# A change to a kernel

A Trainium2 kernel in Tile. Each change is traced through the code before it is run; then its result is given, and at the end why.

## The inputs

From the reference program:

~~~python
D_MODEL = 2048
BATCH = 1
SEQ = 256
DEPTH = 1
N_SUB = 3
D_FF = 5632
POOL_WINDOWS = (2, 4, 8, 16)
POOL_GROUPS = len(POOL_WINDOWS)
POOL_GROUP_W = D_MODEL // 8
POOL_W = POOL_GROUPS * POOL_GROUP_W
HEAD_DIM = 64
N_HEADS = 16
N_KV_HEADS = 2
GQA_GROUP = N_HEADS // N_KV_HEADS
WINDOW = 128
BLK = 128
NUM_BUCKETS = 32
MAX_EXACT = NUM_BUCKETS // 2
REL_MAX_DIST = 128
EPS = 1e-6
NEG_INF = -1e30
IN_SPLITS = (POOL_W, N_HEADS * HEAD_DIM, N_KV_HEADS * HEAD_DIM, N_KV_HEADS * HEAD_DIM, D_MODEL, D_MODEL)
IN_W = sum(IN_SPLITS)
kernel_name = "hybrid_pool_swa_gated_macaron_block"
_drawn_inputs = setup_inputs
def setup_inputs(seed: int = 0) -> dict:
    key = jax.random.key(seed)
    ks = jax.random.split(key, 24)
    L = DEPTH
    def dense(k, shape, fan_in):
        return jax.random.normal(k, shape, jnp.float32) * (fan_in ** -0.5)
    def gain(k, shape, s=0.05):
        return 1.0 + s * jax.random.normal(k, shape, jnp.float32)
    return {
        "x": jax.random.normal(ks[0], (BATCH, SEQ, D_MODEL), jnp.float32),
        "c": jax.random.normal(ks[1], (BATCH, D_MODEL), jnp.float32),
        "w_ada": dense(ks[2], (L, D_MODEL, 3 * N_SUB * D_MODEL), D_MODEL),
        "b_ada": 0.02 * jax.random.normal(ks[3], (L, 3 * N_SUB * D_MODEL), jnp.float32),
        "g_ffn1": gain(ks[4], (L, D_MODEL)),
        "w_ffn1_gu": dense(ks[5], (L, D_MODEL, 2 * D_FF), D_MODEL),
        "w_ffn1_down": dense(ks[6], (L, D_FF, D_MODEL), D_FF),
        "g_mix": gain(ks[7], (L, D_MODEL)),
        "w_in": dense(ks[8], (L, D_MODEL, IN_W), D_MODEL),
        "pool_mix": dense(ks[9], (L, POOL_GROUPS, POOL_GROUP_W, POOL_GROUP_W), POOL_GROUP_W),
        "pool_scale": gain(ks[10], (L, POOL_W), 0.1),
        "w_pool_up": dense(ks[11], (L, POOL_W, D_MODEL), POOL_W),
        "q_gain": gain(ks[12], (L, HEAD_DIM)),
        "k_gain": gain(ks[13], (L, HEAD_DIM)),
        "sinks": jax.random.normal(ks[14], (L, N_HEADS), jnp.float32),
        "rel_bias": 0.5 * jax.random.normal(ks[15], (NUM_BUCKETS, N_HEADS), jnp.float32),
        "w_attn_up": dense(ks[16], (L, N_HEADS * HEAD_DIM, D_MODEL), N_HEADS * HEAD_DIM),
        "w_o": dense(ks[17], (L, D_MODEL, D_MODEL), D_MODEL),
        "g_ffn2": gain(ks[18], (L, D_MODEL)),
        "w_ffn2_gu": dense(ks[19], (L, D_MODEL, 2 * D_FF), D_MODEL),
        "w_ffn2_down": dense(ks[20], (L, D_FF, D_MODEL), D_FF),
    }
def setup_inputs(seed=0):
    import zlib
    import numpy as np
    out = dict(_drawn_inputs(seed))
    spreads = {}
    factors = {'g_ffn1': 2.735,
     'g_mix': 3.112,
     'q_gain': 8.0,
     'k_gain': 8.0,
     'sinks': 21.376,
     'g_ffn2': 3.079}
    for name, (base, spread) in spreads.items():
        noise = np.random.default_rng([zlib.crc32(name.encode()), seed]).standard_normal(out[name].shape)
        drawn = base * np.exp(spread * noise) if base else spread * noise
        out[name] = __import__('jax').numpy.asarray(drawn.astype(out[name].dtype))
    for name, factor in factors.items():
        out[name] = (out[name] * factor).astype(out[name].dtype)
    return out
~~~

## The kernel

This version passes the check below. Parts that the changes do not touch are left out, as marked.

~~~python
# ... lines 1 to 3 stand in the diff
from concourse import mybir
from concourse._compat import with_exitstack
from concourse.masks import make_identity
F32 = mybir.dt.float32
F32R = mybir.dt.float32r
BF16 = mybir.dt.bfloat16
AF = mybir.ActivationFunctionType
ALU = mybir.AluOpType
AX = mybir.AxisListType
P = 128
D = 2048
S = 256
T = S // P
DFF = 5632
KD = D // P
KF = DFF // P
NH, NKV, HD = 16, 2, 64
POOL_WINDOWS = (2, 4, 8, 16)
PW = 1024
GW = 256
EPS = 1e-6
NEG = -1e30
CW = 512
SW = 1024
NB = 32
TOE = 384
RAW = 6
# ... lines 31 to 36 stand in the diff
                w_o, g_ffn2, w_ffn2_gu, w_ffn2_down, pool_w, onehot, out):
    nc = tc.nc
    pool = lambda name, bufs=1, **kw: ctx.enter_context(tc.tile_pool(name=name, bufs=bufs, **kw))
    const = pool("const")
    sb = pool("sb")
    ps = pool("ps", space=bass.MemoryType.PSUM)
    dram = pool("dram", space=bass.MemoryType.DRAM)
    uid = [0]
    def nm(s):
        uid[0] += 1
# ... lines 47 to 58 stand in the diff
    nc.gpsimd.memset(ones_f, 1.0)
    ones = const.tile([P, P], F32R, name="ones")
    nc.vector.tensor_copy(ones, ones_f)
    x_sb = const.tile([P, T, D], F32, name="x_sb")
    KG, KB = 3 * KD + PW // P, 6 * KD
    gcol = const.tile([P, KG], F32, name="gcol")
# ... lines 65 to 70 stand in the diff
    def acc_sum(b, a):
        w = a.shape[1]
        hi = t_([P, w], "t2", T2, F32R)
        lo = t_([P, w], "t2", T2, F32R)
        nc.scalar.copy(hi, a)
        nc.vector.tensor_tensor(lo, a, hi.bitcast(F32), ALU.subtract)
        nc.tensor.matmul(b, ones, hi, start=True, stop=False)
        nc.tensor.matmul(b, ones, lo, start=False, stop=True)
    def mod_col(j, b, c0):
        k, n = c0 // P, b.shape[1] // P
        d = t_([P, n, P], "t2", T2)
        nc.vector.tensor_tensor(d, b.rearrange("p (a q) -> p a q", a=n),
                                ident.unsqueeze(1).to_broadcast([P, n, P]), ALU.mult)
        m = mcol[:, j, k:k + n]
        nc.vector.tensor_reduce(m, d, AX.X, ALU.add)
        i, o = j // 3, j % 3
        bc = bcol[:, (2 * i + o) * KD + k:(2 * i + o) * KD + k + n]
        if o == 0:
            nc.vector.tensor_tensor(m, m, bc, ALU.add)
        else:
            nc.vector.scalar_tensor_tensor(out=m, in0=m, scalar=1.0, in1=bc, op0=ALU.add, op1=ALU.add)
            nc.vector.tensor_tensor(m, m, gcol[:, i * KD + k:i * KD + k + n], ALU.mult)
    def ada_item(j, c0, i, a):
        if i == 0:
            a.append(t_([P, SW], "acc", 2))
# ... lines 96 to 98 left out
        raw = t_([P, 2, SW], "raw", RAW)
        nc.sync.dma_start(raw, ada_v[:, 2 * i:2 * i + 2, j * D + c0:j * D + c0 + SW])
        for k in range(2):
            sc = cs[:, 2 * i + k:2 * i + k + 1]
            if i == k == 0 and j % 3 != 2:
                nc.vector.tensor_scalar_mul(a[0], raw[:, k, :], sc)
            else:
                nc.vector.scalar_tensor_tensor(out=a[0], in0=raw[:, k, :], scalar=sc, in1=a[0],
                                               op0=ALU.mult, op1=ALU.add)
        if i < 7:
            return
        for o in range(0, SW, CW):
            b = bank()
            acc_sum(b, a[0][:, o:o + CW])
            if j % 3 == 2:
                if j not in gates:
                    gates[j] = t_([P, D], "gate", 1)
                nc.scalar.activation(gates[j][:, c0 + o:c0 + o + CW], b, AF.Copy, scale=1.0 if j == 5 else 0.5)
            else:
                mod_col(j, b, c0 + o)
    side, sidec = [], [0, 0]
    def ada_side(js, rate):
        sidec[:] = [0, rate]
        for j, c0 in js:
            a = []
            side.extend(lambda j=j, c0=c0, i=i, a=a: ada_item(j, c0, i, a) for i in range(8))
# ... lines 125 to 141 stand in the diff
            c0, cw = self.cols
            raw = t_([P, n, cw], "raw", RAW)
            nc.sync.dma_start(raw, self.w[k0 * P:(k0 + n) * P, c0:c0 + cw].rearrange("(k p) n -> p k n", p=P))
            return raw
        def prep(self, k, raw_k, extra=False, fine=False):
            c0, cw = self.cols
            if extra:
                wx = t_([P, 2, cw], "sg", 1, F32R)
                wh, wl = wx[:, 0, :], wx[:, 1, :]
            else:
                wh = t_([P, cw], "wh", 3, F32R)
                wl = t_([P, cw], "wl", 3, F32R)
            nc.scalar.copy(wh, raw_k)
            step = CW if fine else cw
            for o in range(0, cw, step):
                e = slice(o, o + step)
                nc.vector.tensor_tensor(wl[:, e], raw_k[:, e], wh[:, e].bitcast(F32), ALU.subtract)
            return k, wh, wl, self.stat(k)
        def mm(self, item, t, chunks=None, k0=0, k1=None):
            k, wh, wl, (hi, lo) = item
            if self.banks is None:
                self.take()
            first, last = k == k0, k == (self.nk if k1 is None else k1) - 1
            sl = slice(t * P, (t + 1) * P)
            ch = [(i, slice(*self.chunks[i])) for i in range(len(self.chunks))]
            ch = [(i, slice(o.start, o.start + o.stop)) for i, o in ch if chunks is None or i in chunks]
            for i, o in ch:
                nc.tensor.matmul(self.banks[t][i], hi[:, sl], wh[:, o], start=first, stop=False)
            for i, o in ch:
# ... lines 171 to 176 stand in the diff
                self.mm(item, t, None, k0, k1)
    def run(s, hooks=None, k0=0, k1=None):
        grp = min(2 * SW // s.cols[1], 4)
        k1 = s.nk if k1 is None else k1
        for ka in range(k0, k1, grp):
            n = min(grp, k1 - ka)
            raw = s.load(ka, n)
            for k in range(n):
                s.step(ka + k, raw[:, k, :])
                if hooks and (ka + k) in hooks:
                    hooks[ka + k]()
            sidec[0] += sidec[1]
            while side and sidec[0] >= 1:
                sidec[0] -= 1
                side.pop(0)()
        return s.banks
    def pair_T(src, f0, dst_fn):
        b = bank()
        for f in range(2):
            for t in range(T):
                nc.tensor.transpose(b[:, (2 * f + t) * P:(2 * f + t + 1) * P], src(t, f0 + f), ident)
        dst_fn(f0, b)
    ssq = const.tile([P, T, 5], F32, name="ssq")
    nc.gpsimd.memset(ssq, 2 * EPS)
    st = const.tile([P, 8, T], F32, name="st")
    def sumsq(t, n):
        junk = t_([P, CW], "junk", 1, BF16)
        nc.scalar.activation(junk, x_sb[:, t, n * CW:(n + 1) * CW], AF.Square, scale=(D / 2) ** -0.5,
                             accum_out=ssq[:, t, n:n + 1])
    def rsqrt2(v2, s0, r0, a):
        nc.scalar.activation(s0, v2, AF.Sqrt, scale=0.5)
        nc.vector.reciprocal(r0, s0)
        if v2.shape[1] == 1:
            nc.vector.scalar_tensor_tensor(out=a, in0=v2, scalar=r0, in1=r0, op0=ALU.mult, op1=ALU.mult)
        else:
            nc.vector.tensor_tensor(a, r0, r0, ALU.mult)
            nc.vector.tensor_tensor(a, a, v2, ALU.mult)
        nc.vector.tensor_scalar(a, a, -0.25, 1.5, ALU.mult, ALU.add)
    def rstd(t):
        v2, s0, r0, a = (st[:, i, t:t + 1] for i in range(4))
        nc.vector.tensor_reduce(v2, ssq[:, t, :], AX.X, ALU.add)
        rsqrt2(v2, s0, r0, a)
    def scaled(n, t):
        xn = t_([P, CW], "t2", T2)
# ... lines 221 to 228 left out
    def h_mod(b, n, t, jb, hh, hl, fine=False, fs=range(4)):
# ... lines 230 to 232 left out
        for f, k in ks:
            g_, b_, src = mcol[:, jb + 1, k:k + 1], mcol[:, jb, k:k + 1], b[:, f * P:(f + 1) * P]
# ... lines 235 to 249 left out
    def split_stat(src, kept=None):
        cache = {}
        def halves(hi, lo, k, n):
            nc.scalar.copy(hi, src[:, k:k + n, :])
            nc.vector.tensor_tensor(lo, src[:, k:k + n, :], hi.bitcast(F32), ALU.subtract)
            return hi, lo
        def stat(k):
            ka = k - k % 2
            c = cache if kept is None or not 4 <= k < 4 + KD else kept[2]
            if ka not in c:
                n = min(2, src.shape[1] - ka)
                if c is cache:
                    hl_ = [t_([P, 2, S], tag, 2, F32R)[:, :n, :] for tag in ("sh", "sl")]
                else:
                    hl_ = [a[:, ka - 4:ka - 2, :] for a in kept[:2]]
                c[ka] = halves(*hl_, ka, n)
            hi, lo = c[ka]
            return hi[:, k - ka, :], lo[:, k - ka, :]
        return stat
    def residual(banks, c0, jgate, after, toks=range(T), chunks=range(2)):
        for t in toks:
            for i in chunks:
                cs_ = slice(c0 + i * CW, c0 + (i + 1) * CW)
                y = t_([P, CW], "t2", T2)
                nc.vector.tensor_tensor(y, banks[t][i], gates[jgate][:, cs_], ALU.mult)
                nc.vector.tensor_tensor(x_sb[:, t, cs_], x_sb[:, t, cs_], y, ALU.add)
                after(t, (c0 + i * CW) // CW)
    def sqrt_table():
        nc.scalar.activation(st[:, 6, 0:1], ssq[:, 1, 1:2], AF.Sqrt)
    def tail(s, c0, jgate, after):
        items = []
        for ka in range(s.nk - TAIL, s.nk, 2):
            raw = s.load(ka, 2)
# ... lines 283 to 295 left out
    def transition(s, c0, jgate, jb, nxt):
        tl = tail(s, c0, jgate, sumsq)
        next(tl)
        rstd(0)
        xn = scaled(0, 0)
        next(tl)
        hh, hl = new_h()
        h_mod(h_T(xn), 0, 0, jb, hh, hl, True)
        n = nxt(lambda k: (hh[:, k, :], hl[:, k, :]))
        items = []
        for ka in range(0, TAIL, 2):
            raw = n.load(ka, 2)
            for k in range(2):
                items.append(n.prep(ka + k, raw[:, k, :], extra=len(items) == TAIL - 1, fine=True))
            if ka == 0:
                next(tl, None)
                rstd(1)
                xn = scaled(0, 1)
        for it in items:
            n.mm(it, 0)
        h_mod(h_T(xn), 0, 1, jb, hh, hl, True)
        for t in range(T):
            h_tok(1, t, jb, hh, hl)
        for it in items:
            n.mm(it, 1)
# ... lines 321 to 366 stand in the diff
    c_row = t_([KD, P], "t2", T2)
    nc.sync.dma_start(c_row, c[0].rearrange("(k p) -> k p", p=P))
    for t in range(T):
        nc.sync.dma_start(x_sb[:, t, :], x[0, t * P:(t + 1) * P, :])
    grow = t_([KG, P], "t2", T2)
    for i, g in enumerate((g_ffn1, g_mix, g_ffn2, pool_scale)):
        n = g.shape[1] // P
        nc.gpsimd.dma_start(grow[i * KD:i * KD + n, :], g[0].rearrange("(k p) -> k p", p=P))
    brow = t_([KB, P], "t2", T2)
    for i in range(3):
        nc.gpsimd.dma_start(brow[2 * KD * i:2 * KD * (i + 1), :],
                            b_ada[0, 3 * i * D:(3 * i + 2) * D].rearrange("(k p) -> k p", p=P))
    def ada_load(c0, w, k0):
        nk = SW // w
        raw = t_([P, nk, 2, w], "raw", RAW)
        for j in (1, 0):
            nc.sync.dma_start(raw[:, :, j, :], ada_v[:, k0:k0 + nk, j * D + c0:j * D + c0 + w])
        return raw
    def ada_acc(acc, r, kk, first):
        sc = cs[:, kk:kk + 1]
        if first:
            nc.vector.tensor_scalar_mul(acc, r, sc)
        else:
            nc.vector.scalar_tensor_tensor(out=acc, in0=r, scalar=sc, in1=acc, op0=ALU.mult, op1=ALU.add)
    def ada_col(k, n, j, sums):
        m = mcol[:, j, k:k + n]
        if j == 0:
            nc.vector.tensor_tensor(m, sums, bcol[:, k:k + n], ALU.add)
        else:
# ... lines 396 to 405 stand in the diff
        return b
    def h_pair(b, k):
        h = t_([P, 2, S], "t2", T2)
        for f in range(2):
            nc.scalar.activation(h[:, f, :], b[:, f, :], AF.Identity, scale=mcol[:, 1, k + f:k + f + 1],
                                 bias=mcol[:, 0, k + f:k + f + 1])
        nc.scalar.copy(hh[:, k:k + 2, :], h)
        nc.vector.tensor_tensor(hl[:, k:k + 2, :], h, hh[:, k:k + 2, :].bitcast(F32), ALU.subtract)
    actT = t_([P, KF, S], "big", 1)
    region = lambda a: actT[:, a:a + 8, :].rearrange("p a b -> p (a b)").rearrange("p (t n) -> p t n", t=T)
    part = [region(a) for a in (0, 24, 8, 32, 16)] + [t_([P, T, SW], "gate", 1), t_([P, T, SW], "sg", 1)]
    cols = [(i // 2 * SW + (0 if i % 2 or i == NS - 1 else DFF), SW) for i in range(NS)]
# ... lines 418 to 464 stand in the diff
    bsum = [[bank_at(2 * j + a, (P, 1)) for a in range(2)] for j in range(2)]
    acc0 = t_([P, 2, 2 * P], "acc", 2)
    def first_pe(kk, j):
# ... lines 468 to 568 stand in the diff
    nc.gpsimd.memset(rel[NB:NB + 1, :], NEG)
    nc.sync.dma_start(rel[0:NB, :], rel_bias)
    oh = t_([NB + 1, TOE], "t2", T2)
    nc.sync.dma_start(oh, onehot)
    toe = dram.tile([NH, TOE], F32, name="toe")
    def toeplitz():
        bt = bank((P, TOE))
        nc.tensor.matmul(bt[:NH, :], rel, oh, start=True, stop=True)
        rt = t_([NH, TOE], "t2", T2)
        nc.vector.tensor_copy(rt, bt[:NH, :])
        nc.sync.dma_start(toe, rt)
    toeplitz()
    sink = const.tile([P, NH], F32, name="sink")
# ... lines 582 to 587 left out
    flip = const.tile([P, P], F32, name="flip")
    nc.gpsimd.memset(flip, 0.0)
    nc.gpsimd.affine_select(out=flip, in_=flip, compare_op=ALU.not_equal, fill=1.0, base=-(P - 1),
                            pattern=[[1, P]], channel_multiplier=1)
    def carve(o, *shape):
        n = 1
        for s_ in shape:
# ... lines 595 to 600 left out
    def evac(banks, dst):
        for t in range(T):
            for i, b in enumerate(banks[t]):
                w = b.shape[1]
                nc.scalar.copy(dst[:, t, i * CW:i * CW + w], b)
    b, hh, hl = transition(s, SW, 2, 3, lambda stat: Set(WI, KD, (QO, PW), stat, flip=False))
    big = t_([P, KF * S], "big", 1)
# ... lines 608 to 620 left out
    ada_side([(j, c) for j in (5, 6) for c in (0, SW)] + [(7, SW)], 0.56)
# ... lines 622 to 625 left out
    def qk_norm():
# ... lines 627 to 640 left out
        for a in range(0, 8, 2):
            def dst(f0, b):
                nc.scalar.activation(qT[:, f0:f0 + 2, :].rearrange("p a b -> p (a b)"), b, AF.Copy, scale=gq[:, 0:1])
# ... lines 644 to 659 left out
    def heads(h0):
        l, kv = lg, h0 // 8
        bias = [t_([P, 2, S], "sh", 2) for _ in range(2)]
# ... lines 663 to 689 left out
    def heads_out(h0):
# ... lines 691 to 698 left out
        b0 = bank((P, 2, P))
# ... lines 700 to 737 left out
    for half_ in range(2):
        c0 = half_ * SW
        sa = sig(run(Set(WI, KD, (GA + c0, SW), hstat), hk), sa_)
        yp = run(Set(w_pool_up[0], 8, (c0, SW), split_stat(mixT)))
        for t in range(T):
            for i in range(2):
                a = sa[:, t, i * CW:(i + 1) * CW]
                nc.vector.tensor_tensor(a, yp[t][i], a, ALU.mult)
        sgb = sig(run(Set(WI, KD, (GB + c0, SW), hstat), hk2 if half_ == 0 else None), t_([P, T, SW], "sg", 1))
        ya = run(Set(w_attn_up[0], 8, (c0, SW), split_stat(attnT)))
        for t in range(T):
            for i in range(2):
                a = sgb[:, t, i * CW:(i + 1) * CW]
                nc.vector.tensor_tensor(a, ya[t][i], a, ALU.mult)
                nc.vector.tensor_tensor(a, a, sa[:, t, i * CW:(i + 1) * CW], ALU.add)
        def tr(sgb=sgb, half_=half_):
            def dst(f, b):
                k = half_ * 8 + f
                nc.scalar.copy(mT[:, k:k + 2, :].rearrange("p a b -> p (a b)"), b)
            for f in range(0, 8, 2):
                pair_T(lambda t, f: sgb[:, t, f * P:(f + 1) * P], f, dst)
        hk = {3: tr}
    residual(run(Set(w_o[0], KD, (0, SW), split_stat(mT)), hk), 0, 5, sumsq)
    sqrt_table()
    s = Set(w_o[0], KD, (SW, SW), split_stat(mT))
    run(s, None, 0, KD - TAIL)
    flush()
    ov = out[0].rearrange("(t p) d -> p t d", p=P)
# ... lines 766 to 774 stand in the diff
        'pool_scale', 'w_pool_up', 'q_gain', 'k_gain', 'sinks', 'rel_bias', 'w_attn_up', 'w_o',
        'g_ffn2', 'w_ffn2_gu', 'w_ffn2_down']
_OUTS = [((1, S, D), 'float32')]
def _shape_constants():
    import numpy as np
    pw = np.zeros((4, P, TOE), np.float32)
    for g, w in enumerate(POOL_WINDOWS):
        full = np.zeros((S, S), np.float64)
        for t in range(S):
            lo = max(t + 1 - w, 0)
            full[lo:t + 1, t] = 1.0 / min(t + 1, w)
            full[t, t] -= 1.0
        pw[g, :, 0:S] = full[0:P]
        pw[g, :, S:] = full[P:, P:]
# ... lines 789 to 797 left out
def kernel(**inputs):
# ... lines 799 to 805 left out
    for name in _INS:
        a = _np.ascontiguousarray(inputs[name])
        arrays[f"in_{name}_dram"] = a
        args.append(nc.dram_tensor(f"in_{name}_dram", a.shape, _mybir.dt.from_np(a.dtype), kind="ExternalInput").ap())
    for name, a in zip(("pool_w", "onehot"), _shape_constants()):
        arrays[f"const_{name}_dram"] = a
        args.append(nc.dram_tensor(f"const_{name}_dram", a.shape, _mybir.dt.from_np(a.dtype), kind="ExternalInput").ap())
    for i, (shape, dtype) in enumerate(_OUTS):
        dt = _mybir.dt.from_np(_np.dtype(dtype))
        args.append(nc.dram_tensor(f"out_{i}_dram", shape, dt, kind="ExternalOutput").ap())
# ... lines 816 to 819 left out
~~~

## The check

Each version is built for the chip and then run in the instruction-level simulator with its race detector on. The run must end, and the outputs must be finite and agree with the reference within bounds. A version can fail by a data race, a semaphore race, a deadlock, NaN or inf, wrong values, a read of memory that it has not written, or a refusal by the build. The simulator fills memory that was never written with NaN and refuses most reads of bytes that still belong to an earlier tile. Tile gives a tile its slot at its first write; tiles of one tag take their slots in the order in which the code first writes them, while other ready work may be reordered; a deadlock over slots is found when the kernel is built. The race detector takes semaphore waits and drains, with what follows from them, as order. Queue order serves between TensorE's matmuls and transposes, except in the row-tile case below; on another engine it does not order a compute instruction's write after an earlier compute instruction's read, whatever the distance. It also counts as data races, when nothing orders them, two engines on one PSUM bank and 32-partition quadrant, reads included; two matmuls from different row tiles of one tiling mode into one bank and quadrant; and two Pool instructions in which different Q7 cores both read or both write the same 16 partitions, the cores being counted from each operand's start partition. A wait on an engine's compute instruction covers its earlier compute instructions. Most reads of SBUF or PSUM bytes last written under another tensor's name are refused, padding included.

## Change 1, to the kernel above

~~~diff
--- before.py
+++ after.py
@@ -1,3 +1,4 @@
+from collections import deque
 from contextlib import ExitStack
 import concourse.bass as bass
 import concourse.tile as tile
@@ -31,6 +32,7 @@
 T2 = 3
 TAIL = 4
 NS = 7
+LAG = 2
 @with_exitstack
 def trunk_layer(ctx, tc, x, c, w_ada, b_ada, g_ffn1, w_ffn1_gu, w_ffn1_down, g_mix, w_in,
                 pool_mix, pool_scale, w_pool_up, q_gain, k_gain, sinks, rel_bias, w_attn_up,
@@ -47,12 +49,16 @@
         return f"{s}_{uid[0]}"
     def t_(shape, tag, bufs=1, dt=F32):
         return sb.tile(list(shape), dt, tag=tag, bufs=bufs, name=nm(tag))
-    cur, rr = [0], [0]
+    cur, rr, held = [0], [0], set()
     def bank_at(i, shape):
         return ps.tile(list(shape), F32, tag=f"bank{i}", name=nm("bank"))
     def bank(shape=(P, CW)):
-        rr[0] = (rr[0] + 1) % 4
-        return bank_at((1 - cur[0]) * 4 + rr[0], shape)
+        for _ in range(4):
+            rr[0] = (rr[0] + 1) % 4
+            i = (1 - cur[0]) * 4 + rr[0]
+            if i not in held:
+                return bank_at(i, shape)
+        raise RuntimeError("no bank free in the written order")
     ident = const.tile([P, P], F32, name="ident")
     make_identity(nc, ident)
     ones_f = const.tile([P, P], F32, name="ones_f")
@@ -65,6 +71,24 @@
     bcol = const.tile([P, KB], F32, name="bcol")
     psc = gcol[:, 3 * KD:]
     cs = const.tile([P, KD], F32, name="cs")
+    late, plan, pushed, done = deque(), {}, [0], [0]
+    def turn_():
+        for f in late.popleft():
+            f()
+        for f in plan.pop(done[0], ()):
+            f()
+        done[0] += 1
+    def push(f):
+        late.append([f])
+        pushed[0] += 1
+        while len(late) > LAG:
+            turn_()
+    def drain():
+        while late:
+            turn_()
+    def at(n, f, first=False):
+        fs = plan.setdefault(max(n, done[0]), [])
+        fs.insert(0, f) if first else fs.append(f)
     ada_v = w_ada[0].rearrange("(k p) n -> p k n", p=P)
     mcol = const.tile([P, 9, KD], F32, name="mcol")
     gates = {}
@@ -125,17 +149,63 @@
     def flush():
         while side:
             side.pop(0)()
+    def ada_plan(js, n0, rate):
+        x = [n0]
+        def sums(j, c0, a, n):
+            hl_ = []
+            def halves(o):
+                hi, lo = t_([P, CW], "t2", T2, F32R), t_([P, CW], "t2", T2, F32R)
+                nc.scalar.copy(hi, a[0][:, o:o + CW])
+                nc.vector.tensor_tensor(lo, a[0][:, o:o + CW], hi.bitcast(F32), ALU.subtract)
+                hl_[:] = [hi, lo]
+            def use(o):
+                b = bank()
+                nc.tensor.matmul(b, ones, hl_[0], start=True, stop=False)
+                nc.tensor.matmul(b, ones, hl_[1], start=False, stop=True)
+                if j % 3 == 2:
+                    if j not in gates:
+                        gates[j] = t_([P, D], "gate", 1)
+                    nc.scalar.activation(gates[j][:, c0 + o:c0 + o + CW], b, AF.Copy, scale=1.0 if j == 5 else 0.5)
+                else:
+                    mod_col(j, b, c0 + o)
+            for i in range(2):
+                at(n + 2 * i, lambda i=i: halves(i * CW))
+                at(n + 2 * i + 1, lambda i=i: use(i * CW))
+        for j, c0 in js:
+            a, r = [], []
+            for kk in range(KD):
+                def go(j=j, c0=c0, kk=kk, a=a, r=r):
+                    if kk == 0:
+                        a.append(t_([P, SW], "acc", 2))
+                        if j % 3 == 2:
+                            nc.gpsimd.memset(a[0], 0.0)
+                            nc.sync.dma_start(a[0][0:1, :], b_ada[0:1, j * D + c0:j * D + c0 + SW])
+                    if kk % 2 == 0:
+                        r[:] = [t_([P, 2, SW], "raw", RAW)]
+                        nc.sync.dma_start(r[0], ada_v[:, kk:kk + 2, j * D + c0:j * D + c0 + SW])
+                    sc = cs[:, kk:kk + 1]
+                    if kk == 0 and j % 3 != 2:
+                        nc.vector.tensor_scalar_mul(a[0], r[0][:, 0, :], sc)
+                    else:
+                        nc.vector.scalar_tensor_tensor(out=a[0], in0=r[0][:, kk % 2, :], scalar=sc, in1=a[0],
+                                                       op0=ALU.mult, op1=ALU.add)
+                at(int(x[0]), go)
+                x[0] += 1 / rate
+            sums(j, c0, a, int(x[0]))
     class Set:
         def __init__(self, w, nk, cols, stat, flip=True, late=False):
             self.w, self.nk, self.stat = w, nk, stat
             c0, cw = self.cols = cols
             self.chunks = [(o, min(CW, cw - o)) for o in range(0, cw, CW)]
-            self.flip, self.banks = flip, None
+            self.flip, self.late, self.banks = flip, late, None
             if not late:
                 self.take()
         def take(self):
             if self.flip:
                 cur[0] = 1 - cur[0]
+            if self.late:
+                held.update(range(cur[0] * 4, cur[0] * 4 + 4))
+                self.group = cur[0]
             self.banks = [[bank_at(cur[0] * 4 + 2 * t + i, (P, w)) for i, (_, w) in enumerate(self.chunks)]
                           for t in range(T)]
         def load(self, k0, n):
@@ -171,6 +241,16 @@
                 nc.tensor.matmul(self.banks[t][i], lo[:, sl], wh[:, o], start=False, stop=False)
             for i, o in ch:
                 nc.tensor.matmul(self.banks[t][i], hi[:, sl], wl[:, o], start=False, stop=last)
+        def free(self, t, i):
+            held.discard(self.group * 4 + 2 * t + i)
+            return self.banks[t][i]
+        def pushes(self, ka, kb, k0=0, k1=None):
+            grp = min(2 * SW // self.cols[1], 4)
+            for a in range(ka, kb, grp):
+                raw = self.load(a, min(grp, kb - a))
+                for k in range(a, min(a + grp, kb)):
+                    item = self.prep(k, raw[:, k - a, :])
+                    push(lambda item=item: [self.mm(item, t, None, k0, k1) for t in range(T)])
         def step(self, k, raw_k, k0=0, k1=None):
             item = self.prep(k, raw_k)
             for t in range(T):
@@ -321,46 +401,65 @@
         ht = lambda m: (lambda: [h_tok(m, t, jb, hh, hl) for t in range(T)])
         run(n, {4: ht(2), 8: ht(3)}, TAIL)
         return n.banks, hh, hl
-    def store_T(src, f0, n, actT):
-        def dst(f, b):
-            k = f0 // P + f
-            nc.scalar.copy(actT[:, k:k + 2, :].rearrange("p a b -> p (a b)"), b)
-        return [lambda f=f: pair_T(lambda t, f: src[:, t, f * P:(f + 1) * P], f, dst) for f in range(0, n // P, 2)]
-    def silu_to(sg, g):
-        for t in range(T):
-            for i in range(len(g[0])):
-                nc.scalar.activation(sg[:, t, i * CW:(i + 1) * CW], g[t][i], AF.Silu)
-    def times(sg, u):
-        for t in range(T):
-            for i in range(len(u[0])):
-                a = sg[:, t, i * CW:(i + 1) * CW]
-                nc.vector.tensor_tensor(a, u[t][i], a, ALU.mult)
-    def hook(fs):
-        return {3: lambda: [f() for f in fs]} if fs else None
-    def ffn(w_gu, w_down, hh, hl, actT, f0, pend, sg, g, jgate, after):
+    def turn_T(src, f0, n, actT, at_blocks, at_moves):
+        z = []
+        def blocks(t):
+            if not z:
+                z.append(t_([P, T, n], "raw", RAW))
+            nc.vector.transpose(z[0][:, t, :], src[:, t, 0:n])
+        def move(i, j):
+            k, m = f0 // P, n // P
+            nc.scalar.copy(actT[32 * j:32 * j + 32, k:k + m, :].rearrange("p k (t i r) -> p k t i r", t=T, i=4)[:, :, :, i, :],
+                           z[0][32 * i:32 * i + 32].rearrange("p t (k j r) -> p k t j r", j=4, r=32)[:, :, :, j, :])
+        for t in range(T):
+            at(at_blocks(t), lambda t=t: blocks(t))
+        for q in range(16):
+            at(at_moves(q), lambda q=q: move(q // 4, q % 4))
+    def ffn(w_gu, w_down, hh, hl, actT, f0, sg, g, jgate, after, js, rate):
         stat = lambda k: (hh[:, k, :], hl[:, k, :])
+        tk = [(t, i) for t in range(T) for i in range(2)]
+        def silus(sg, banks):
+            for t, i in tk:
+                if i * CW < sg.shape[2]:
+                    nc.scalar.activation(sg[:, t, i * CW:(i + 1) * CW], banks(t, i), AF.Silu)
+        if g is not None:
+            sg = t_([P, T, SW], "sg", 1)
+            silus(sg, lambda t, i: g[t][i])
+        ada_plan(js, pushed[0], rate)
         while f0 < DFF:
             fw = min(SW, DFF - f0)
             if sg is None:
-                if g is None:
-                    g = run(Set(w_gu, KD, (f0, fw), stat), hook(pend))
-                    pend = []
+                s = Set(w_gu, KD, (f0, fw), stat, late=True)
+                s.pushes(0, KD)
                 sg = t_([P, T, fw], "sg", 1)
-                silu_to(sg, g)
-                g = None
-            times(sg, run(Set(w_gu, KD, (DFF + f0, fw), stat), hook(pend)))
-            pend = store_T(sg, f0, fw, actT)
+                late[-1].append(lambda s=s, sg=sg: silus(sg, s.free))
+            s = Set(w_gu, KD, (DFF + f0, fw), stat, late=True)
+            s.pushes(0, KD)
+            def times(t, i, s=s, sg=sg):
+                a = sg[:, t, i * CW:(i + 1) * CW]
+                nc.vector.tensor_tensor(a, s.free(t, i), a, ALU.mult)
+            e = pushed[0] - 1
+            for q, (t, i) in enumerate((t, i) for t in range(T) for i in range(len(s.chunks))):
+                at(e + q // 2, lambda t=t, i=i, times=times: times(t, i), True)
+            u = 2 if f0 + fw < DFF < f0 + fw + SW else 1
+            turn_T(sg, f0, fw, actT, lambda t: e + u * (2 + t), lambda q: e + u * (5 + q))
             sg = None
             f0 += fw
         kept = (*new_h(), {})
-        s = Set(w_down, KF, (0, SW), split_stat(actT, kept))
-        b = run(s, hook(pend))
-        residual(b, 0, jgate, after)
+        s = Set(w_down, KF, (0, SW), split_stat(actT, kept), late=True)
+        s.pushes(0, KF)
+        e = pushed[0] - 1
+        for q, (t, i) in enumerate(tk):
+            at(e + q, lambda t=t, i=i, s=s: (s.free(t, i), residual(s.banks, 0, jgate, after, (t,), (i,))), True)
         if jgate == 2:
-            sqrt_table()
-        s = Set(w_down, KF, (SW, SW), split_stat(actT, kept))
-        run(s, None, 0, KF - TAIL)
-        flush()
+            at(e + 4, sqrt_table)
+        s = Set(w_down, KF, (SW, SW), split_stat(actT, kept), late=True)
+        s.pushes(0, KF - TAIL, 0, KF)
+        drain()
+        for n in sorted(plan):
+            for f in plan.pop(n):
+                f()
+        held.clear()
         return s
     order = tc.manual_schedule()
     order.__enter__()
@@ -396,10 +495,12 @@
             nc.vector.scalar_tensor_tensor(out=m, in0=sums, scalar=1.0, in1=bcol[:, KD + k:KD + k + n],
                                            op0=ALU.add, op1=ALU.add)
             nc.vector.tensor_tensor(m, m, gcol[:, k:k + n], ALU.mult)
-    def x_T(k, b):
+    def x_row(k):
         xn = t_([P, T, 2 * P], "t2", T2)
         for t in range(T):
             nc.scalar.activation(xn[:, t, :], x_sb[:, t, k * P:(k + 2) * P], AF.Copy, scale=st[:, 4, t:t + 1])
+        return xn
+    def x_T(xn, b):
         for f in range(2):
             for t in range(T):
                 nc.tensor.transpose(b[:, f, t * P:(t + 1) * P], xn[:, t, f * P:(f + 1) * P], ident)
@@ -418,47 +519,7 @@
     xT_sb = actT[:, 40:44, :]
     hh, hl = new_h()
     hstat = lambda k: (hh[:, k, :], hl[:, k, :])
-    segs = [(i, 0, 2) for i in range(6)] + [(6, 0, 6)] + [(i, 2, 6) for i in (5, 4, 3, 2, 1)] + [(0, 2, 10)]
-    segs += [(i, 6, 10) for i in range(1, 6)] + [(6, 6, KD)] + [(i, 10, KD) for i in (5, 4, 3, 2, 1, 0)]
-    pairs = [(n, ka) for n, (i, k0, k1) in enumerate(segs) for ka in range(k0, k1, 2)]
-    sets, raws, items = {}, {}, {}
-    def load(p, split=False):
-        n, ka = pairs[p]
-        if n not in sets:
-            sets[n] = Set(w_ffn1_gu[0], KD, cols[segs[n][0]], hstat, late=True)
-        c0, cw = sets[n].cols
-        raws[p] = raw = t_([P, 2, cw], "raw", RAW)
-        src = w_ffn1_gu[0][ka * P:(ka + 2) * P, c0:c0 + cw].rearrange("(k p) n -> p k n", p=P)
-        for k in range(2) if split else [slice(0, 2)]:
-            nc.sync.dma_start(raw[:, k], src[:, k])
-    def prep(p, k):
-        n, ka = pairs[p]
-        items[p, k] = sets[n].prep(ka + k, raws[p][:, k, :])
-    def mm(p, k):
-        n, ka = pairs[p]
-        for t in range(T):
-            sets[n].mm(items[p, k], t, None, segs[n][1], segs[n][2])
-    def evac(p):
-        n, ka = pairs[p]
-        i, k0, k1 = segs[n]
-        if ka + 2 < k1:
-            return
-        for t in range(T):
-            for c_ in range(2):
-                e = slice(c_ * CW, (c_ + 1) * CW)
-                a, b = part[i][:, t, e], sets[n].banks[t][c_]
-                if k0 == 0:
-                    nc.scalar.copy(a, b)
-                else:
-                    nc.vector.tensor_tensor(a, b, a, ALU.add)
-                if k1 == KD:
-                    if i % 2 or i == NS - 1:
-                        nc.scalar.activation(a, a, AF.Silu)
-                    else:
-                        g = part[i + 1][:, t, e]
-                        nc.vector.tensor_tensor(g, a, g, ALU.mult)
     braw = [ada_load(0, 2 * P, k0) for k0 in (0, 4, 8, 12)]
-    load(0, True)
     cb = bank_at(4, (P, KD))
     nc.tensor.transpose(cb, c_row, ident[:KD, :KD])
     nc.scalar.activation(cs, cb, AF.Silu)
@@ -468,101 +529,110 @@
         for a in range(2):
             nc.tensor.matmul(bsum[j][a], braw[kk // 4][:, kk % 4, j, a * P:(a + 1) * P], cs[:, kk:kk + 1],
                              start=kk == 0, stop=False)
-    for k0 in range(0, KD, 4):
-        r = braw[k0 // 4]
-        if k0 < 12:
-            for kk in (k0, k0 + 2):
-                for j in (1, 0):
-                    first_pe(kk, j)
-                ada_acc(acc0, r[:, kk - k0 + 1], kk + 1, kk == 0)
+    def first_dve(k0):
+        for kk in range(k0 + 1, k0 + 4):
+            ada_acc(acc0, braw[k0 // 4][:, kk - k0], kk, kk == 1)
+    for t in range(T):
+        for n in range(4):
+            sumsq(t, n)
+    for j in (1, 0):
+        first_pe(0, j)
+    first_dve(0)
+    v2, s0, r0, a0 = (st[:, i, :] for i in range(4))
+    nc.vector.tensor_reduce(v2, ssq, AX.X, ALU.add)
+    for j in (1, 0):
+        first_pe(4, j)
+    first_dve(4)
+    rsqrt2(v2, s0, r0, a0)
+    nc.vector.tensor_tensor(st[:, 4, :], r0, a0, ALU.mult)
+    for col, row in ((gcol, grow), (bcol, brow)):
+        n = row.shape[0]
+        b = bank_at(4, (P, n))
+        nc.tensor.transpose(b, row, ident[:n, :n])
+        nc.vector.tensor_copy(col, b)
+    b0 = x_T(x_row(0), bank_at(5, (P, 2, S)))
+    for k in (2, 4):
+        b = x_T(x_row(k), bank_at(5 + k // 2, (P, 2, S)))
+        nc.scalar.copy(xT_sb[:, k - 2:k, :], b)
+    for j in (1, 0):
+        first_pe(8, j)
+    first_dve(8)
+    for j in (1, 0):
+        for kk in range(13, KD):
+            ada_acc(acc0[:, j], braw[3][:, kk - 12, j], kk, False)
+        first_pe(12, j)
+        for a in range(2):
+            nc.tensor.matmul(bsum[j][a], acc0[:, j, a * P:(a + 1) * P], ones_f[:, 0:1], start=False, stop=True)
+        for a in range(2):
+            ada_col(a, 1, j, bsum[j][a])
+    segs = [(i, 0, 2) for i in range(6)] + [(6, 0, 6)] + [(i, 2, 6) for i in (5, 4, 3, 2, 1)] + [(0, 2, 10)]
+    segs += [(i, 6, 10) for i in range(1, 6)] + [(6, 6, KD)] + [(i, 10, KD) for i in (5, 4, 3, 2, 1, 0)]
+    def evac(i, k0, k1, s, t, c_):
+        e = slice(c_ * CW, (c_ + 1) * CW)
+        a, b = part[i][:, t, e], s.free(t, c_)
+        if k0 == 0:
+            nc.scalar.copy(a, b)
         else:
+            nc.vector.tensor_tensor(a, b, a, ALU.add)
+        if k1 == KD:
+            if i % 2 or i == NS - 1:
+                nc.scalar.activation(a, a, AF.Silu)
+            else:
+                g = part[i + 1][:, t, e]
+                nc.vector.tensor_tensor(g, a, g, ALU.mult)
+    for k, n0, rate, e in ((2, 0, 4 / 3, 12), (6, 16, 0.84, 36), (10, 36, 0.7, 60), (14, 58, 1.5, 70)):
+        n = 2 if k == 14 else 4
+        nk = SW // (n * P)
+        acc, raw = [], []
+        def rows(kk, k=k, n=n, nk=nk, acc=acc, raw=raw):
+            if kk == 0:
+                acc.append(t_([P, 2, n * P], "acc", 2))
+            if kk % nk == 0:
+                raw[:] = [ada_load(k * P, n * P, kk)]
+            ada_acc(acc[0], raw[0][:, kk % nk], kk, kk == 0)
+        def end(k=k, n=n, acc=acc):
+            b = bank((P, 2, n))
             for j in (1, 0):
-                for kk in (k0, k0 + 2):
-                    ada_acc(acc0[:, j], r[:, kk - k0 + 1, j], kk + 1, False)
-                    first_pe(kk, j)
-                for a in range(2):
-                    nc.tensor.matmul(bsum[j][a], acc0[:, j, a * P:(a + 1) * P], ones_f[:, 0:1], start=False, stop=True)
-                for a in range(2):
-                    ada_col(a, 1, j, bsum[j][a])
-        if k0 < 8:
-            t = k0 // 4
-            for n in range(4):
-                sumsq(t, n)
-            rstd(t)
-            nc.vector.tensor_tensor(st[:, 4, t:t + 1], st[:, 2, t:t + 1], st[:, 3, t:t + 1], ALU.mult)
-        if k0 == 4:
-            for col, row in ((gcol, grow), (bcol, brow)):
-                n = row.shape[0]
-                b = bank_at(4, (P, n))
-                nc.tensor.transpose(b, row, ident[:n, :n])
-                nc.vector.tensor_copy(col, b)
-        if k0 == 8:
-            b0 = x_T(0, bank_at(5, (P, 2, S)))
-            for k in (2, 4):
-                b = x_T(k, bank_at(5 + k // 2, (P, 2, S)))
-                nc.scalar.copy(xT_sb[:, k - 2:k, :], b)
-            load(1)
-            prep(0, 0)
-            prep(0, 1)
-    h = t_([P, 2, S], "t2", T2)
-    for f in range(2):
-        nc.scalar.activation(h[:, f, :], b0[:, f, :], AF.Identity, scale=mcol[:, 1, f:f + 1], bias=mcol[:, 0, f:f + 1])
-        nc.scalar.copy(hh[:, f, :], h[:, f, :])
-        nc.vector.tensor_tensor(hl[:, f, :], h[:, f, :], hh[:, f, :].bitcast(F32), ALU.subtract)
-    blocks = [(2, 2, (0, 1, 2, 3), 5), (4, 2, (4, 5, 6, 6), 7), (6, 4, (8, 9, 10, 11, 12, 13, 15, 16), 18),
-              (10, 4, (17, 19, 20, 21, 22, 24, 25, 26), 28), (14, 2, (28, 30, 31, 32), 35)]
-    pieces, ends, accs, araw = {}, {}, {}, {}
-    for k, n, at, e in blocks:
-        for i, s_ in enumerate(at):
-            pieces.setdefault(s_, []).append((k, n, i))
-        ends[e] = (k, n)
-    def piece_load(k, n, i):
-        araw[k, i] = ada_load(k * P, n * P, i * (SW // (n * P)))
-    def piece(k, n, i):
-        if i == 0:
-            accs[k] = t_([P, 2, n * P], "acc", 2)
-        nk = SW // (n * P)
-        for kk in range(nk):
-            ada_acc(accs[k], araw[k, i][:, kk], i * nk + kk, i + kk == 0)
-    def block_end(k, n):
-        b = bank((P, 2, n))
-        for j in (1, 0):
-            for a in range(n):
-                nc.tensor.matmul(b[:, j, a:a + 1], accs[k][:, j, a * P:(a + 1) * P], ones_f[:, 0:1],
-                                 start=True, stop=True)
-            ada_col(k, n, j, b[:, j, :])
+                for a in range(n):
+                    nc.tensor.matmul(b[:, j, a:a + 1], acc[0][:, j, a * P:(a + 1) * P], ones_f[:, 0:1],
+                                     start=True, stop=True)
+            for j in (1, 0):
+                ada_col(k, n, j, b[:, j, :])
+        for kk in range(KD):
+            at(n0 + int(kk / rate), lambda rows=rows, kk=kk: rows(kk))
+        at(e, end)
         for q in range(k, k + n, 2):
-            h_pair(xT_sb[:, q - 2:q, :] if q < 6 else x_T(q, bank((P, 2, S))), q)
-    def turn(p):
-        return store_T(part[2 * p + 1], p * SW, SW, actT)
-    small = {}
-    for s_, fs in ((45, turn(2)), (51, turn(1))):
-        for i, f in enumerate(fs):
-            small.setdefault(s_ + i, []).append(f)
-    for q in pieces.get(0, ()):
-        piece_load(*q)
-    for p in range(len(pairs)):
-        if p + 2 < len(pairs):
-            load(p + 2)
-        for q in pieces.get(p + 1, ()):
-            piece_load(*q)
-        if p + 1 < len(pairs):
-            prep(p + 1, 0)
-        mm(p, 0)
-        if p in ends:
-            block_end(*ends[p])
-        for f in small.get(p, ()):
-            f()
-        if p + 1 < len(pairs):
-            prep(p + 1, 1)
-        mm(p, 1)
-        for q in pieces.get(p, ()):
-            piece(*q)
-        evac(p)
-    pend = turn(0)
+            if q < 6:
+                at(e + q // 4, lambda q=q: h_pair(xT_sb[:, q - 2:q, :], q))
+            else:
+                xn, o = [], (q - k) // 2
+                at(e - 1 + o, lambda q=q, xn=xn: xn.append(x_row(q)))
+                at(e + 1, lambda q=q, xn=xn: h_pair(x_T(xn[0], bank((P, 2, S))), q))
+    n0 = 0
+    for i, k0, k1 in segs:
+        s = Set(w_ffn1_gu[0], KD, cols[i], hstat, late=True)
+        if n0 == 0:
+            raw = t_([P, 2, SW], "raw", RAW)
+            for k in range(2):
+                nc.sync.dma_start(raw[:, k, :], w_ffn1_gu[0][k * P:(k + 1) * P, cols[i][0]:cols[i][0] + SW])
+            h = t_([P, 2, S], "t2", T2)
+            for f in range(2):
+                nc.scalar.activation(h[:, f, :], b0[:, f, :], AF.Identity, scale=mcol[:, 1, f:f + 1],
+                                     bias=mcol[:, 0, f:f + 1])
+                nc.scalar.copy(hh[:, f, :], h[:, f, :])
+                nc.vector.tensor_tensor(hl[:, f, :], h[:, f, :], hh[:, f, :].bitcast(F32), ALU.subtract)
+                item = s.prep(f, raw[:, f, :])
+                push(lambda item=item, s=s: [s.mm(item, t, None, 0, 2) for t in range(T)])
+        else:
+            s.pushes(k0, k1, k0, k1)
+        n0 = pushed[0] - 1
+        for q, (t, c_) in enumerate((t, c_) for t in range(T) for c_ in range(2)):
+            at(n0 + (q // 2 if k1 > 2 else 0), lambda i=i, k0=k0, k1=k1, s=s, t=t, c_=c_: evac(i, k0, k1, s, t, c_), True)
+        if k1 == KD and i in (4, 2, 0):
+            turn_T(part[i + 1], i // 2 * SW, SW, actT, lambda t: n0 + 2 + t, lambda q: n0 + 5 + q // 2 * (2 if i else 1))
+    s = ffn(w_ffn1_gu[0], w_ffn1_down[0], hh, hl, actT, NS // 2 * SW, part[NS - 1], None, 2, sumsq,
+            [(j, c) for j in (2, 4, 3) for c in (0, SW)] + [(7, 0)], 0.78)
     order.__exit__(None, None, None)
-    ada_side([(j, c) for j in (2, 4, 3) for c in (0, SW)] + [(7, 0)], 0.82)
-    s = ffn(w_ffn1_gu[0], w_ffn1_down[0], hh, hl, actT, NS // 2 * SW, pend, part[NS - 1], None, 2, sumsq)
     WI = w_in[0]
     QO, KO, UO, GA, GB = PW, PW + NH * HD, 0, PW + NH * HD + 2 * NKV * HD, PW + NH * HD + 2 * NKV * HD + D
     rel = const.tile([NB + 1, NH], F32, name="rel")
@@ -766,9 +836,9 @@
     def store(t, n):
         nc.sync.dma_start(ov[:, t, n * CW:(n + 1) * CW], x_sb[:, t, n * CW:(n + 1) * CW])
     g, hh, hl = transition(s, SW, 5, 6, lambda stat: Set(w_ffn2_gu[0], KD, (0, SW), stat, flip=False))
-    ada_side([(8, 0), (8, SW)], 0.15)
     actT = t_([P, KF, S], "big", 1)
-    s = ffn(w_ffn2_gu[0], w_ffn2_down[0], hh, hl, actT, 0, [], None, g, 8, store)
+    with tc.manual_schedule():
+        s = ffn(w_ffn2_gu[0], w_ffn2_down[0], hh, hl, actT, 0, None, g, 8, store, [(8, 0), (8, SW)], 0.25)
     for _ in tail(s, SW, 8, store):
         pass
 _INS = ['x', 'c', 'w_ada', 'b_ada', 'g_ffn1', 'w_ffn1_gu', 'w_ffn1_down', 'g_mix', 'w_in', 'pool_mix',
~~~

### Trace

1. The hunks in order.
 - Import `deque`; `LAG = 2`.
 - `bank()` skips indices in `held`, and raises if all four are held.
 - `late/plan/pushed/done`: a delayed queue of matmul items and a plan keyed by turn.
 - `ada_plan`: tags `acc`, `raw`, `t2`, `gate`, and `bank()`.
 - `Set`: `take` marks four banks held, `free` releases one, `pushes` loads, prepares and queues.
 - `turn_T`: 32x32 VectorE transposes into a `raw` tile, then 16 ScalarE copies into `actT`, replacing the TensorE `store_T`.
 - `ffn`: rewritten on pushes.
 - Start of the kernel: `x_row`/`x_T` split, first ada block reordered, segments planned.
 - `manual_schedule` now covers both ffn calls.

2. Turn arithmetic. `push` increments `pushed`, then pops while `len(late) > 2`. Turn n runs item n's matmuls, then `plan[n]`, and only when push n+2 is made or, for the last two of an ffn, in `drain()`. A segment registers with `n0 = pushed[0] - 1` while `done = pushed - 2`, so turn n0 is still ahead, and no planned evacuation can run before its matmuls.

3. Do the `wh`/`wl` slots (3) hold? After a push two items wait; `prep` of the next makes three live; the push pops one. Three fit. For `sh`/`sl` (2 slots of a pair), late items k-2 and k-1 share one pair while an even k opens the next. Across the two down sets, pair 42 and pair 0 make two.

4. `raw` (6 slots): one weight load, one ada raw, and how many `z`? Turning i=4 ends at n0+19, and i=2 starts its blocks 12 pushes later at n0+14; its moves end at n0+31, while i=0 starts at n0+26. At most two `z` overlap. In ffn, with u=2 the moves reach e'+40 and the last block begins at e'+34, again two. Four live of six. Slots come from a free pool, so a long-lived `z` does not block the rotation.

5. `t2` (3): at turn 35 `x_row(6)`, at 36 `x_row(8)`, at 37 `h` makes three, but the first is read by `x_T` before `h` is written. In ffn `hi`, `lo` plus one `y` or one `d` is three. At the start `c_row`, `grow`, `brow` fill three, and the transposes into `cb`, `gcol`, `bcol` come before `x_row(0)`. This balances exactly.

6. `acc` (2): ada block k=2 uses turns 0 to 12, k=6 16 to 36, k=10 36 to 60, k=14 58 to 70. At 36, `end` for k=6 was registered before the next `rows`. In `ada_plan`, `sums` ends at n+3 while the next accumulator starts at n: two live.

7. Is `hh` ready? Segment (6,0,6) starts at turn 12, so k=2 is turn 14 and k=4 turn 16; `h_pair` for them runs at 12 and 13. Segment (0,2,10) starts at 38, so k=6 is 42, written at 37. (6,6,16) starts at 66: k=10 is turn 70, written at 61; k=14 is 74, written at 71. `prep` takes only a view of `hh`, so the read is in `mm`. All writes are written first.

8. PSUM groups. The first take flips `cur` to 1, banks 4 to 7; `cb` and the row transposes (bank 4), `b0` (5) and the two `x_T` banks (6, 7) are read earlier, and `bsum` sits in 0 to 3. For `k1 == 2` all four evacuations are at n0, before the next take; otherwise two at n0 and two at n0+1, the same group being retaken at least four turns later. `first=True` places evacuation before `bank()` callers of that turn, so at least two are free.

9. The 512-wide sets free only i=0, so banks 1 and 3 of each group stay held. Can `bank()` run dry? Both `times` calls are at e, freeing 0 and 2. The following down set retakes the gate set's group and frees all four over e..e+3. Two remain available at every point; `held.clear()` ends it.

10. `first_pe`/`first_dve`: PE takes kk = 0, 4, 8, 12; VectorE takes 1–3, 5–7, 9–11, 13–15. `kk == 1` writes `acc0` first. Only `first_pe(0)` has `start`, and the ones matmul has `stop`, so each row is counted once. `rsqrt2` on [P,2] takes the tensor_tensor branch, and `st[:, 4, :]` is `r0*a0` as before.

11. `turn_T` indices. The transpose gives z[32i+p, t, 128k+32j+r] = src[32i+r, t, 128k+32j+p]. `move` puts it at actT[32j+p, k, 128t+32i+r], the wanted feature-major layout. Both views are p k t r: 32 partitions, 8x2x32. The later free dims stay inside one partition's row, as the Trainium skill's SBUF page asks, and starts are multiples of 32. The skill's VectorE page describes the transpose as 32x32 blocks, SBUF to SBUF. It has no dtype rule for 4-byte elements; the printed lines do not settle that.

12. Overwriting in `actT`: i=4's product in `part[5]` (gate tag) goes to 16..23, region of `part[4]`, already consumed by the multiply. i=2 moves `part[3]` into 8..15 (part 2's region), i=0 moves `part[1]` into 0..7. Block f0=3072 writes 24..31, part 1's region, at e+5 onward, with part 1 transposed at n0+3, sixteen pushes before. Closed by the written order and Tile's tracking.

13. Are moves written before down reads them? The last block's moves end at e+20; its k=40 is prepared at push e+41. The u=2 block ends at e'+40 with k=32 near e'+65. Both precede. `kept` is first written at k=4, when only down items remain in `late`.

14. `sg` (1 slot): blocks read it by e+3, or e+6 for u=2; the next `silus` writes at e+16. `gates[2]` replaces `part[5]` some 20 turns after ffn starts; part 5's transposes are already written.

15. Does `ada_plan` finish? ffn1 has 16+32+32+44+40 = 164 pushes; seven halves at 0.78 need about 147. gates[2] is complete after about 45 turns, against a residual at 123. In ffn2 two halves at 0.25 need 131, with the residual near 219. Leftovers run after `drain()`.

16. Accumulation ends: `pushes(0, KF - TAIL, 0, KF)` never gives `stop`; `tail` does later. Late lambdas bind `s`, `sg`, `q` as defaults; `evac` is redefined only after ffn1 drains. Whether left-out lines use the removed helpers or rebind `at`, `late` cannot be seen.

17. Weighing: no fault was found in slots, banks, indices or orders. The riskiest new access is `move` crossing quadrants out of `z` into regions that held `part`; the plan turns n0+2+t for blocks and n0+5 onward for moves close it. The fp32 VectorE transpose and a second `manual_schedule` leave a build doubt. The forecast is a pass.

Verdict before the run: it passes the check (chance of passing: 77 in 100).

### Result

The version passed the check.

## Why change 1 passed

A near version deadlocked:

~~~text
DeadlockException: Deadlock detected!
Tile bank_213_1106 (needed by I-1107, InstMatmult from kernel.py::585) is waiting for a slot of tag 'bank2' of pool 'ps' (bufs=1); all of that tag's slots are held by bank_195_1008.
Tile raw_235_1242 (needed by I-1243, InstDMACopy from kernel.py::206) is waiting for a slot of tag 'raw' of pool 'sb' (bufs=6); all of that tag's slots are held by raw_206_1084, raw_216_1122, raw_221_1155, raw_226_1183, raw_229_1203, raw_234_1238.
Tile big_1174_6432 (needed by I-6433, InstDMACopy from kernel.py::678) is waiting for a slot of tag 'big' of pool 'sb' (bufs=1); all of that tag's slots are held by big_4_98.
[cut]
~~~

From that version to this one (the hunks that bear on the fault; 6 others are left out):

~~~diff
--- before.py
+++ after.py
@@ -50,10 +50,14 @@
     def t_(shape, tag, bufs=1, dt=F32):
         return sb.tile(list(shape), dt, tag=tag, bufs=bufs, name=nm(tag))
-    cur, rr = [0], [0]
+    cur, rr, held = [0], [0], set()
     def bank_at(i, shape):
         return ps.tile(list(shape), F32, tag=f"bank{i}", name=nm("bank"))
     def bank(shape=(P, CW)):
-        rr[0] = (rr[0] + 1) % 4
-        return bank_at((1 - cur[0]) * 4 + rr[0], shape)
+        for _ in range(4):
+            rr[0] = (rr[0] + 1) % 4
+            i = (1 - cur[0]) * 4 + rr[0]
+            if i not in held:
+                return bank_at(i, shape)
+        raise RuntimeError("no bank free in the written order")
     ident = const.tile([P, P], F32, name="ident")
     make_identity(nc, ident)
@@ -83,6 +87,7 @@
         while late:
             turn_()
-    def at(n, f):
-        plan.setdefault(max(n, done[0]), []).append(f)
+    def at(n, f, first=False):
+        fs = plan.setdefault(max(n, done[0]), [])
+        fs.insert(0, f) if first else fs.append(f)
     ada_v = w_ada[0].rearrange("(k p) n -> p k n", p=P)
     mcol = const.tile([P, 9, KD], F32, name="mcol")
@@ -193,5 +198,5 @@
             c0, cw = self.cols = cols
             self.chunks = [(o, min(CW, cw - o)) for o in range(0, cw, CW)]
-            self.flip, self.banks = flip, None
+            self.flip, self.late, self.banks = flip, late, None
             if not late:
                 self.take()
@@ -199,4 +204,7 @@
             if self.flip:
                 cur[0] = 1 - cur[0]
+            if self.late:
+                held.update(range(cur[0] * 4, cur[0] * 4 + 4))
+                self.group = cur[0]
             self.banks = [[bank_at(cur[0] * 4 + 2 * t + i, (P, w)) for i, (_, w) in enumerate(self.chunks)]
                           for t in range(T)]
@@ -234,4 +242,7 @@
             for i, o in ch:
                 nc.tensor.matmul(self.banks[t][i], hi[:, sl], wl[:, o], start=False, stop=last)
+        def free(self, t, i):
+            held.discard(self.group * 4 + 2 * t + i)
+            return self.banks[t][i]
         def pushes(self, ka, kb, k0=0, k1=None):
             grp = min(2 * SW // self.cols[1], 4)
@@ -558,5 +570,5 @@
     def evac(i, k0, k1, s, t, c_):
         e = slice(c_ * CW, (c_ + 1) * CW)
-        a, b = part[i][:, t, e], s.banks[t][c_]
+        a, b = part[i][:, t, e], s.free(t, c_)
         if k0 == 0:
             nc.scalar.copy(a, b)
@@ -569,5 +581,5 @@
                 g = part[i + 1][:, t, e]
                 nc.vector.tensor_tensor(g, a, g, ALU.mult)
-    for k, n0, rate, e in ((2, 0, 4 / 3, 12), (6, 16, 0.75, 38), (10, 38, 0.75, 62), (14, 60, 1.0, 70)):
+    for k, n0, rate, e in ((2, 0, 4 / 3, 12), (6, 16, 0.84, 36), (10, 36, 0.7, 60), (14, 58, 1.5, 70)):
         n = 2 if k == 14 else 4
         nk = SW // (n * P)
@@ -616,5 +628,5 @@
         n0 = pushed[0] - 1
         for q, (t, c_) in enumerate((t, c_) for t in range(T) for c_ in range(2)):
-            at(n0 + (q // 2 if k1 > 2 else 0), lambda i=i, k0=k0, k1=k1, s=s, t=t, c_=c_: evac(i, k0, k1, s, t, c_))
+            at(n0 + (q // 2 if k1 > 2 else 0), lambda i=i, k0=k0, k1=k1, s=s, t=t, c_=c_: evac(i, k0, k1, s, t, c_), True)
         if k1 == KD and i in (4, 2, 0):
             turn_T(part[i + 1], i // 2 * SW, SW, actT, lambda t: n0 + 2 + t, lambda q: n0 + 5 + q // 2 * (2 if i else 1))
~~~

The change could most easily have broken at a `bank()` call on the turn when the previous set is only half evacuated.

In the near version the segment `(1, 2, 6)` ran turns 34 to 37, so its evacuations fell on turns 37 and 38. `end` for `k=6` was planned for turn 38 long before, and `at` appended, so `end` ran ahead of the second pair. That segment is the twelfth set, group 0. By then the thirteenth had flipped `cur` to 1, and this was the second `bank()` call, so `rr` gave bank2, the t=1, i=0 bank still unread.

The message agrees: `bank_213_1106` waits for `bank_195_1008` on `bank2`. Counting from the hunk header, kernel.py::585 is the matmul in `end`. The code decides: under `manual_schedule` the evacuation stood later in the written order, and bufs=1 left no other slot. The raw and big lines likely follow from this stall.

Three edits close it. `e` becomes 36, where the call gets bank6, evacuated at 34. `True` puts evacuations first in a turn. `if i not in held` skips unread banks. Which edit alone suffices was not run. Near `e = 62` had the same placement, with evacuations at 61 and 62, but by the same count that call would get bank5, whose evacuation at 61 was already written.

On a chip. No chip run of this version is shown, and a pass in the simulator leaves that open.

The trace in hindsight. The forecast was right. Step 8 decided it, by evacuation before `bank()` callers, with step 9 for the 512-wide sets. Step 6 put `end` for `k=6` at 36, but no step mentioned that 36 and 60 lie off the evacuation turns.

Step 12 is false in one number: "sixteen pushes before". Sixteen separates n0=111 from e=127; the transpose at n0+3=114 precedes the moves from e+5=132 by 18 turns. The conclusion stands. Step 11's 8x2x32 holds only for the 1024-wide blocks; the 512-wide last block gives 4x2x32, with the same mapping.

The other counts recompute: 164 pushes, about 147 for seven halves, 123, 219, n0+31, e'+40.

The pass settles step 11's fp32 transpose and the second `manual_schedule` for build and simulator only. Step 16 left helper uses in unseen lines open; the pass settles that for this version.

To carry over. When work is replayed from a turn plan under a manual schedule, check for each rotating PSUM bank request that the last read of that bank's earlier tile is already written, including the order of callbacks within one turn.
